# A change to a kernel

A Trainium2 kernel in raw Bass. Each change is traced through the code before it is run; then its result is given, and at the end why.

## The inputs

From the reference program:

~~~python
D_MODEL = 1024
BATCH = 1
SEQ = 512
DEPTH = 2
MEM_LEN = 256
Q_BLOCK = 128
NSA_Q_BLOCK = 32
N_BUCKETS = 32
MAX_DISTANCE = 128
RMS_EPS = 1e-6
ROPE_THETA = 10000.0
NEG_INF = -1e30
D_FF = 2816
A_HEADS = 8
A_KV = 2
A_GRP = A_HEADS // A_KV
A_DH = 64
CMP_LEN = 32
CMP_STRIDE = 16
SLC_LEN = 64
SLC_TOP = 16
WIN = 512
FORCE_BONUS = 1e3
B_HEADS = 8
B_DH = 64
IDX_HEADS = 8
IDX_DH = 32
IDX_TOPK_MAX = 256
C_HEADS = 8
C_Q_RANK = 256
C_KV_RANK = 128
C_DN = 64
C_DR = 32
C_DV = 64
D_HEADS = 4
D_DH = 64
D_DV = 128
X_HEADS = 4
X_DH = 128
N_BIAS_HEADS = A_HEADS + B_HEADS + D_HEADS
EV_SIZES = (A_HEADS * A_DH, 6 * A_KV * A_DH, 3 * A_HEADS,
            B_HEADS * B_DH, B_DH, B_DH, IDX_HEADS * IDX_DH, IDX_DH, IDX_HEADS)
EV_IN = sum(EV_SIZES)
EV_OUT = A_HEADS * A_DH + B_HEADS * B_DH
OD_SIZES = (C_Q_RANK, C_KV_RANK, C_DR, D_HEADS * 2 * D_DH, D_HEADS * 2 * D_DH, D_HEADS * D_DV)
OD_IN = sum(OD_SIZES)
OD_OUT = C_HEADS * C_DV + D_HEADS * D_DV
~~~

The reference program's inputs, by name, type and shape:

~~~text
x: float32 [1, 512, 1024]
mem: float32 [1, 256, 1024]
rel_bias_table: float32 [32, 20]
norm_pre: float32 [2, 4, 1024]
norm_post: float32 [2, 4, 1024]
mem_norm: float32 [2, 1024]
ffn_wg: float32 [2, 2, 1024, 2816]
ffn_wu: float32 [2, 2, 1024, 2816]
ffn_wd: float32 [2, 2, 2816, 1024]
ev_w_in: float32 [1, 1024, 2240]
ev_cmp_pe: float32 [1, 2, 32, 64]
ev_cmp_w: float32 [1, 2, 32, 64, 64]
ev_w_out: float32 [1, 1024, 1024]
od_w_in: float32 [1, 1024, 1952]
od_q_norm: float32 [1, 256]
od_kv_norm: float32 [1, 128]
od_w_uq: float32 [1, 256, 768]
od_w_ukv: float32 [1, 128, 1024]
od_lambda: float32 [1, 4, 64]
od_subln: float32 [1, 128]
od_w_out: float32 [1, 1024, 1024]
xa_wq: float32 [2, 1024, 512]
xa_wkv: float32 [2, 1024, 1024]
xa_wo: float32 [2, 512, 1024]
~~~

## The kernel

This version passes the check below. Parts that the changes do not touch are left out, as marked.

~~~python
import math
import numpy as np
import concourse.bass as bass
from concourse import mybir
F32, F32R, BF16, I32 = mybir.dt.float32, mybir.dt.float32r, mybir.dt.bfloat16, mybir.dt.int32
ACT, ALU = mybir.ActivationFunctionType, mybir.AluOpType
P = 128
D, T, MEM, DFF, DEPTH = 1024, 512, 256, 2816, 2
KC = D // P
NT = T // P
MT = MEM // P
FC = DFF // P
# ... lines 13 to 16 left out
CMP_LEN, CMP_STRIDE = 32, 16
N_CMP = (T - CMP_LEN) // CMP_STRIDE + 1
GC = 32
DN, DR, DV = 64, 32, 128
EPS = 1e-6
NEG = -1e30
TAKEN = -3e38
LAM_INIT = 0.8 - 0.6 * math.exp(-0.3)
LINE = T + P - 1
LINE_BYTES = 128
RSQRT_SEED = float(0x5F340000)
NEWTON_A, NEWTON_B, HALLEY = 1.5254416, -0.5250442, 0.375
# ... lines 29 to 34 stand in the diff
IDX_RING = 4
K_ORDER = (0, 2, 1, 3)
SCALE_AT, TURN_AT, OUT_AT = 3, 4, 6
DOWN_TILES = (8, 7, 7)
EV_IN, OD_IN = 19, 16
IQ, IK, VG, KB, QB, KCMP, VCMP, KS, VS, KW, VW, QA = 0, 2, 3, 4, 5, 9, 10, 11, 12, 13, 14, 15
CQ, CKV, KR, DQ, DK, DVT = 0, 2, 3, 4, 8, 12
C_ID, C_CAUSAL, C_ROPE, C_END = 0, P, P + T, P + 3 * T
G_PRE, G_POST, G_MEM, G_Q, G_KV, G_SUB = 0, 64, 128, 144, 146, 147
G_END = 148
def plan():
    units, chunks, u, c = {}, {}, 0, 0
    def add(name, nu, nc_):
# ... lines 48 to 50 left out
    def ffn(n):
        add(f"up{n}", 2 * FC, 2 * FC)
        add(f"down{n}", 3 * KC, KC)
    def cross(n):
        add(f"xkv{n}", 2 * X_HEADS, 2 * X_HEADS)
        add(f"xq{n}", X_HEADS, X_HEADS)
        add(f"xo{n}", KC // 2, KC)
    ffn(0)
    add("ev_in", EV_IN, EV_IN)
    add("ev_out", KC, KC)
# ... lines 61 to 63 left out
    add("od_in", OD_IN, OD_IN)
    add("uq", 2, C_HEADS)
    add("ukv", 1, 4)
    add("od_out", KC, KC)
# ... lines 68 to 80 left out
def build(nc, a):
# ... lines 82 to 102 left out
    h_hi = keep.put("h_hi", [P, KC, T], F32R)
    h_lo = keep.put("h_lo", [P, KC, T], F32R)
    y_ffn = Region(at_h).put("y_ffn", [P, KC, T], F32)
    r_sb = keep.put("r_tok", [P, T], F32)
    sq = [keep.put(f"sq{j}", [P, T], F32) for j in range(2)]
    sq_sum = keep.put("sq_sum", [P, T], F32)
    step = [keep.put(f"step{j}", [P, T], F32) for j in range(2)]
    gains = keep.put("gains", [P, G_END], F32)
    ident = keep.put("ident", [P, P], F32)
    ident_bf = keep.put("ident_bf", [P, P], BF16)
    columns = keep.put("columns", [P, 3], F32)
    ones, zero = columns[:, 0:1], columns[:, 1:2]
    row_ok = columns[:, 2:3]
# ... lines 116 to 119 left out
    coef = keep.put("coef", [P, 8, 2], F32)
# ... lines 121 to 201 left out
    bank = [nc.alloc_psum_tensor(f"bank{b}", [P, 512], F32) for b in range(8)]
    B_STAT, B_RT = 4, 5
# ... lines 204 to 224 left out
    def post_buf(s, c):
        return (step[0], step[1], sq[0], sq[1])[c - 4] if len(HALVED[s]) > 1 else sq[1]
    B_S = [(0, 1, 2) if n == 3 else (0, 1, 2, 5) for n in range(5)]
    sems = {}
    def sem(name):
        sems.setdefault(name, nc.alloc_semaphore(name))
        return sems[name]
# ... lines 232 to 234 left out
    split_done = sem("split_done")
    unit_done = sem("unit_done")
# ... lines 237 to 241 left out
    sq_done = sem("sq_done")
    sq_added = sem("sq_added")
    pre_added = sem("pre_added")
# ... lines 245 to 248 left out
    x_done = sem("x_done")
# ... lines 250 to 253 left out
    hi_done = sem("hi_done")
    lo_done = sem("lo_done")
# ... lines 256 to 281 left out
    q_nope = sem("q_nope")
    mla_chunk = sem("mla_chunk")
    pool_rope = sem("pool_rope")
    rope_added = sem("rope_added")
    mla_ready = sem("mla_ready")
    diff_out = sem("diff_out")
    sub_sq = sem("sub_sq")
    sub_turned = sem("sub_turned")
    sub_normed = sem("sub_normed")
# ... lines 291 to 296 stand in the diff
    aux_in = sem("aux_in")
    out_done = sem("out_done")
    ones_set = sem("ones_set")
    AUX = {"ev": 48, "mem0": 64, "od": 96, "mem1": 112}
    SQ = {}
    n_sq = n_stat = n_rs = n_rt = n_cp = 0
    for kind, k in [("pre", 0), ("post", 1), ("pre", 1), ("mem", 0), ("post", 2), ("pre", 2), ("post", 3), ("pre", 3),
                    ("post", 4), ("pre", 4), ("post", 5), ("pre", 5), ("cq", 0), ("ckv", 0), ("sub", 0), ("mem", 1),
                    ("post", 6), ("pre", 6), ("post", 7), ("pre", 7), ("post", 8)]:
        SQ[kind, k] = dict(sq=n_sq, stat=n_stat, rs=n_rs, rt=n_rt, cp=n_cp)
# ... lines 307 to 320 left out
    X0 = {s: sum((2 * KC if k in HALVED else KC) for k in range(1, s)) for s in range(9)}
# ... lines 322 to 340 left out
    def kind_of(job):
# ... lines 342 to 345 left out
        s = dict(blocks=i + 1, rows=P, w=w, mask=None, k_lo=None, scale=-DH ** -0.5)
        s.update(opens=True, closes=True, turns=True)
# ... lines 348 to 373 left out
        elif kind == "mla":
            s.update(q=mla_q[0:DN + DR, h, q], k=mla_k[0:DN + DR, h, 0:w], scale=-(DN + DR) ** -0.5,
                     v=[mla_v[:, j, P * (h // 2):P * (h // 2) + P] for j in range(i + 1)],
                     parts=[(0, w, od_causal[:, off:off + w], None)], strip=None, out=(h, slice(0, P), q))
        else:
            s.update(q=xq[:, h, q], k=xkv[:, h, :], scale=-P ** -0.5, w=MEM, blocks=MT,
                     v=[xv[:, h, j, :] for j in range(MT)], parts=[(0, MEM, zero[:, 0:1].to_broadcast([P, MEM]), None)],
# ... lines 381 to 409 left out
    def up_ready(engine, unit, k):
        if k < 3:
            engine.wait_ge(mla_chunk, 3 * unit + k + 1)
        else:
            engine.wait_ge(unit_done, UNIT["uq"] + unit + 1)
    def k_rows(n):
        e = DH * (n % 2)
        return ev[e:e + DH, (KS, KW)[n // 2], :]
    def q_head(g):
        chunk, e = q_chunk(g), DH * (g % 2)
        other = DH - e
        return ev[e:e + DH, chunk, :], q_st[g % 4][e:e + DH, :], q_st[g % 4][other:other + DH, :]
# ... lines 422 to 430 stand in the diff
                sp.dma_start(x[:, c, :], a["x"][:, c, :]).then_inc(x_in[c], 16)
            def stream(u0, n, source, first=0, cols=KC * P):
                for k in range(first, n):
                    if (n - k) % R == 0:
                        break
                    if u0 + k >= R:
                        sp.wait_ge(split_done, u0 + k - R + 1)
                    load((u0 + k) % R, source(k), cols)
# ... lines 439 to 441 left out
                with sp.Fori(0, loops) as i:
                    for b in range(R):
                        sp.wait_ge(split_done, R * i + u0 + k + b - R + 1)
                        load((u0 + k + b) % R, source(R * i + k + b), cols)
            def ffn(f):
                first = 0
                if f == 0:
                    for k in range(R):
# ... lines 450 to 455 stand in the diff
                with sp.Fori(0, KC // R) as i:
                    for b in range(3 * R):
                        n, part = b // 3, b % 3
                        at, t = P * sum(DOWN_TILES[:part]), P * DOWN_TILES[part]
                        sp.wait_ge(split_done, 3 * R * i + u0 + b - R + 1)
                        load((u0 + b) % R, a["w_down"][f, R * i + n][:, at:at + t], t)
            ffn(0)
            stream(UNIT["ev_in"], EV_IN, lambda k: a["w_ev_in"][k])
# ... lines 464 to 476 left out
            for half, t in enumerate(HALF):
                for c in range(0, KC, 2):
                    sp.wait_ge(x_done, X0[8] + KC * half + c + 2)
                    sp.dma_start(a["out"][:, c:c + 2, t], x[:, c:c + 2, t]).then_inc(out_done, 16)
            sp.wait_ge(out_done, 16 * KC)
            sp.wait_ge(lines_out, 32)
        @block.gpsimd
        def _(pool):
            pool.memset(ones[:], 1.0).then_inc(ones_set, 1)
            pool.memset(zero[:], 0.0).then_inc(ones_set, 1)
            pool.memset(table[:], NEG).then_inc(ones_set, 1)
            def split(j, cols, u, loaded, free):
                pool.wait_ge(raw_loaded[j], loaded)
                if free is not None:
                    pool.wait_ge(unit_done, free)
                pool.sem_inc(slot_taken, 1)
                pool.tensor_scalar(w_hi[j][:, 0:cols], raw[j][:, 0:cols], 1.0, 0.0, ALU.mult, ALU.add).then_inc(hi_split, 1)
                pool.wait_ge(hi_split, u + 1)
                pool.tensor_tensor(w_lo[j][:, 0:cols], raw[j][:, 0:cols], w_hi[j][:, 0:cols].bitcast(F32),
                                   ALU.subtract).then_inc(split_done, 1)
# ... lines 497 to 509 left out
            def pre_norm(s):
                for c in range(1, KC):
                    pool.wait_ge(sq_done, SQ["pre", s]["sq"] + c + 1)
                    if c > 1:
                        pool.wait_ge(pre_added, PRE_ADD[s] + c - 1)
                    pool.tensor_tensor(sq_sum[:], sq_sum[:], pre_square(s, c), ALU.add).then_inc(pre_added, 1)
            def pre_norm_halves(s):
                n = PRE_ADD[s]
                for half, last in enumerate((KC - 1, POOL_LAST)):
                    total = sq_sum[:, HALF[half]]
                    for c in range(1, last + 1):
                        pool.wait_ge(sq_done, SQ["pre", s]["sq"] + KC * half + c + 1)
                        if c > 1:
                            pool.wait_ge(pre_added, n)
                        pool.tensor_tensor(total, total, sq_slot(KC * half + c), ALU.add).then_inc(pre_added, 1)
# ... lines 525 to 540 left out
            def q_parts(k0, k1):
# ... lines 542 to 544 left out
                for k in range(k0, k1):
# ... lines 546 to 552 left out
                    pool.tensor_scalar(hi, src, 1.0, 0.0, ALU.mult, ALU.add).then_inc(q_hi_done, 1)
                    pool.wait_ge(q_hi_done, k + 1)
                    pool.tensor_tensor(lo, src, hi.bitcast(F32), ALU.subtract).then_inc(q_lo_done, 1)
                    pool.wait_ge(q_lo_done, k + 1)
            def cmp_tokens(n):
# ... lines 558 to 566 left out
                pool.tensor_tensor(cmp_x[DH * odd:DH * odd + DH, kv, :, g, :], blocks, pe_, ALU.add).then_inc(cmp_x_done, 1)
                pool.wait_ge(cmp_x_done, n + 1)
            def k_low():
                for k, n in enumerate(K_ORDER):
                    pool.wait_ge(k_hi_done, 2 * n + 2)
                    e = slice(DH * (n % 2), DH * (n % 2) + DH)
                    for half in range(2):
                        pool.tensor_tensor(k_st[n][1][DH * half:DH * half + DH, :], k_rows(n),
                                           k_st[n][0][e, :].bitcast(F32), ALU.subtract).then_inc(k_lo_pool, 1)
                        pool.wait_ge(k_lo_pool, 2 * k + half + 1)
            def kb_low():
                pool.wait_ge(k_hi_done, 9)
                pool.tensor_tensor(k_st[4][1][:], ev[:, KB, :], k_st[4][0][:].bitcast(F32), ALU.subtract).then_inc(k_lo_pool, 1)
                pool.wait_ge(k_lo_pool, 9)
            def even_projection():
# ... lines 582 to 584 left out
                for k in range(R, EV_IN):
                    straight(UNIT["ev_in"] + k)
                    if k >= EV_IN - 4:
                        pool.wait_ge(split_done, UNIT["ev_in"] + k + 1)
# ... lines 589 to 597 left out
            for n in range(2):
                if n == 1:
# ... lines 600 to 604 left out
                    pool.wait_ge(split_done, UNIT["ukv"] + 1)
                    pool.wait_ge(chunk_out, CHUNK["uq"] + 2)
                    for k in range(4):
                        rows = slice(DR * k, DR * k + DR)
                        pool.tensor_tensor(mla_q[DN:DN + DR, k, :], rope_x[0][rows, :], rope_x[1][rows, :],
                                           ALU.add).then_inc(pool_rope, 1)
# ... lines 611 to 617 left out
        def _(pe):
            def product(b, j, tile, hi, lo, first, last, n=T, at=0):
                w, out = slice(P * tile, P * tile + P), bank[b][:, at:at + n]
                pe.matmul(out, w_hi[j][:, w], hi, start=first, stop=False)
                pe.matmul(out, w_hi[j][:, w], lo, start=False, stop=False)
                return pe.matmul(out, w_lo[j][:, w], hi, start=False, stop=last)
            def chunk_of_unit(u, c, j, b, hi, lo, n=T):
                pe.wait_ge(split_done, u + 1)
# ... lines 626 to 628 left out
                mm.then_inc(unit_done, 1)
# ... lines 630 to 651 left out
            def half_sums(s, half):
                key, first = ("post", s), HALVED[s][0]
                pe.wait_ge(sq_added, ADD[key] + first - 1)
                pe.wait_ge(sq_done, SQ[key]["sq"] + first + (half + 1) * len(HALVED[s]) - half)
# ... lines 656 to 671 left out
            def post_norm(s, fill=None):
# ... lines 673 to 676 left out
                sums(sq_sum, NT, True, False)
                pe.wait_ge(sq_done, SQ[key]["sq"] + KC)
                sums(sq[1], NT, False, True).then_inc(stat_done, 1)
# ... lines 680 to 682 left out
            def spare_unit(name):
                u, c0 = UNIT[name] + R, CHUNK[name]
                pe.wait_ge(split_done, u + 1)
                pe.wait_ge(chunk_out, c0)
                for c in range(KC):
                    mm = product(bank_of(name, R), u % R, c, h_hi[:, c, :], h_lo[:, c, :], c == 0, c == KC - 1)
                mm.then_inc(unit_done, 1)
            def pre_norm(s, name):
                key, u0, c0 = ("pre", s), UNIT[name], CHUNK[name]
                for t in range(2 * KC + LAG[-1]):
                    for k in range(R):
                        i = t - LAG[k]
                        if not 0 <= i < 2 * KC:
                            continue
                        half, c = divmod(i, KC)
                        if k == 0:
                            pe.wait_ge(hi_done, SPLIT[f"pre{s}"] + i + 1)
                            pe.wait_ge(lo_done, SPLIT[f"pre{s}"] + i + 1)
                        if i == 0:
                            pe.wait_ge(split_done, u0 + k + 1)
                            pe.wait_ge(chunk_out, c0 if len(HALVED[s]) == 1 and k >= 2 else c0 - R + k + 1)
                        mm = product((c0 + k) % R, (u0 + k) % R, c, h_hi[:, c, HALF[half]], h_lo[:, c, HALF[half]],
                                     c == 0, c == KC - 1, T // 2, T // 2 * half)
                        if i == 2 * KC - 1:
                            mm.then_inc(unit_done, 1)
                    if t == 1:
                        half_sums(s, 1)
                    if t == 6:
                        turn_half(s, 1)
                    if t == 2 * KC:
                        pe.wait_ge(pre_added, PRE_ADD[s + 1])
                        sums(sq_sum, NT, True, False)
                        pe.wait_ge(sq_done, SQ[key]["sq"] + 2 * KC)
                        for c in range(POOL_LAST + 1, KC):
                            for j in range(2):
                                mm = pe.matmul(bank[B_STAT][:, 2 + j:3 + j], sq_slot(KC + c)[:, P * j:P * j + P], ones[:],
                                               start=False, stop=c == KC - 1, skip_group_check=True)
                        mm.then_inc(stat_done, 1)
                turn_r(key, NT)
                spare_unit(name)
            def pre_norm_by_halves(s, name):
                key, u0, c0 = ("pre", s), UNIT[name], CHUNK[name]
                for half in range(2):
                    for k in range(R):
                        if half == 0:
                            pe.wait_ge(split_done, u0 + k + 1)
                            pe.wait_ge(chunk_out, c0 + k - R + 1)
                        for c in range(4 * half, 4 * half + 4):
                            pe.wait_ge(lo_done, SPLIT[f"pre{s}"] + c + 1)
                            mm = product((c0 + k) % R, (u0 + k) % R, c, h_hi[:, c, :], h_lo[:, c, :], c == 0, c == KC - 1)
                        if half:
                            mm.then_inc(unit_done, 1)
                            if k == 1:
                                pe.wait_ge(pre_added, PRE_ADD[s + 1])
                                sums(sq_sum, NT, True, True).then_inc(stat_done, 1)
# ... lines 738 to 758 stand in the diff
            def ffn(s, f):
                if s:
                    pre_norm(s, f"up{f}")
                else:
                    first_pre_norm()
                chunks(f"up{f}", 2 * FC, R + 1, h_hi, h_lo)
                name = f"down{f}"
                u0, c0 = UNIT[name], CHUNK[name]
                for n in range(KC - 1):
                    for part, tiles in enumerate(DOWN_TILES):
                        u, k0 = u0 + 3 * n + part, sum(DOWN_TILES[:part])
                        pe.wait_ge(split_done, u + 1)
# ... lines 771 to 774 left out
                        for k in range(k0, k0 + tiles):
                            mm = product(bank_of(name, n), u % R, k - k0, act_hi[:, k, :], act_lo[:, k, :],
                                         k == 0, k == FC - 1)
                        mm.then_inc(unit_done, 1)
                for half, t in enumerate(HALF):
                    pe.wait_ge(chunk_out, c0 + (KC - 1 if half else KC - R))
                    for part, tiles in enumerate(DOWN_TILES):
                        u, k0 = u0 + 3 * (KC - 1) + part, sum(DOWN_TILES[:part])
                        pe.wait_ge(split_done, u + 1)
                        for k in range(k0, k0 + tiles):
                            mm = product(bank_of(name, KC - 1, half), u % R, k - k0, act_hi[:, k, t], act_lo[:, k, t], k == 0, k == FC - 1,
# ... lines 786 to 788 left out
                            if half == 1 and k == k0 + tiles - 1:
                                mm.then_inc(unit_done, 1)
# ... lines 791 to 797 left out
            def turn_rows(key, k, src, tiles):
                n = TURN[key] + k
                for i in range(tiles):
                    mm = pe.transpose(bank[B_T[n % 2]][:, P * i:P * i + P], src[:, P * i:P * i + P], ident[:])
                mm.then_inc(turned, 1)
            def attention(phase, hooks={}):
# ... lines 804 to 806 left out
                def logit(s):
# ... lines 808 to 813 left out
                    if phase == 2 and s == 3:
                        pe.wait_ge(lo_done, SPLIT["ckv"] + 1)
# ... lines 816 to 843 left out
                def output(s):
# ... lines 845 to 850 left out
                    if chunk >= 2 and info["opens"] and tokens.start == 0 and features.start == 0:
                        if phase == 2:
                            pe.wait_ge(sub_sq, chunk - 1)
                        else:
                            pe.wait_ge(lo_done, SPLIT[OUT_KEY[phase]] + chunk - 1)
# ... lines 856 to 870 left out
            def out_projection(name, s, mem):
# ... lines 872 to 880 left out
                def fill(share):
                    if share == 0:
                        pe.wait_ge(lo_done, SPLIT[f"mem{mem}"] + KC)
# ... lines 884 to 888 left out
            def even_mixer(s):
                pre_norm(s, "ev_in")
                c0 = CHUNK["ev_in"]
                def half_chunk(c, part):
                    u, b = UNIT["ev_in"] + c, c0 + c
                    if part == 0:
                        pe.wait_ge(split_done, u + 1)
# ... lines 896 to 898 left out
                    if part:
                        mm.then_inc(unit_done, 1)
# ... lines 901 to 938 left out
                pe.wait_ge(lo_done, SPLIT["ev_o"] + KC)
                out_projection("ev_out", s, 0)
            def cross(s, n):
# ... lines 942 to 951 left out
                pe.wait_ge(lo_done, SPLIT[f"xo{n}"] + X_HEADS)
                for c in range(R):
                    pe.wait_ge(split_done, u0 + c // 2 + 1)
# ... lines 955 to 958 left out
                    if c % 2:
                        mm.then_inc(unit_done, 1)
                for half, t in enumerate(HALF):
                    for c in range(R, KC):
                        pe.wait_ge(split_done, u0 + c // 2 + 1)
# ... lines 964 to 969 left out
                        mm.then_inc(half_done if half == 0 or c % 2 == 0 else unit_done, 1)
# ... lines 971 to 974 left out
            def odd_mixer(s):
# ... lines 976 to 978 left out
                pe.wait_ge(sq_done, SQ["cq", 0]["sq"] + 2)
                sums(sq[0], NT, True, False)
                sums(sq[1], NT, False, True).then_inc(stat_done, 1)
                chunks("od_in", 12, 8, h_hi, h_lo)
                turn_r(("cq", 0), NT)
                pe.wait_ge(sq_done, SQ["ckv", 0]["sq"] + 1)
                sums(sq[0], NT, True, True).then_inc(stat_done, 1)
# ... lines 986 to 996 left out
                for h in range(D_HEADS):
                    for i in range(NT):
                        n = NT * h + i
                        mm = pe.matmul(bank[B_STAT][:, n:n + 1], diff_sq[:, h, P * i:P * i + P], ones[:],
# ... lines 1001 to 1004 left out
                pe.wait_ge(lo_done, SPLIT["ckv"] + 1)
                def up_queries(unit):
                    pe.wait_ge(split_done, uq + unit + 1)
                    for m_ in range(4):
                        for k in range(2):
                            mm = product((c0 + m_) % R, (uq + unit) % R, 2 * m_ + k, cq_hi[:, k, :], cq_lo[:, k, :],
                                         k == 0, k == 1)
                        mm.then_inc(*((mla_chunk, 1) if m_ < 3 else (unit_done, 1)))
                up_queries(0)
                pe.wait_ge(split_done, ukv + 1)
# ... lines 1015 to 1025 left out
                for m_ in range(4):
                    mm = product((c0 + m_) % R, jv, m_, ckv_hi[:], ckv_lo[:], True, True)
                    mm.then_inc(*((mla_chunk, 1) if m_ < 3 else (unit_done, 1)))
# ... lines 1029 to 1033 left out
                def turn_sub(h):
                    if h:
                        pe.wait_ge(sub_normed, h)
                    for i in range(NT):
                        r = rs[:, 3, NT * h + i:NT * h + i + 1].to_broadcast([P, P])
                        mm = pe.transpose(bank[B_RT][:, P * i:P * i + P], r, ident[:])
                    mm.then_inc(sub_turned, 1)
                attention(3, {SUB_AT * (h + 1): lambda h=h: turn_sub(h) for h in range(D_HEADS)})
                pe.wait_ge(lo_done, SPLIT["od_o"] + C_HEADS)
# ... lines 1043 to 1055 left out
            cross(6, 1)
            ffn(7, 3)
        @block.scalar
        def _(act):
            def pre_norm_parts(s):
                def square(c):
                    ring = len(pre_ring(s))
                    if c > ring:
# ... lines 1064 to 1076 stand in the diff
                    if i == 5:
                        act.wait_ge(stat_done, SQ["post", s]["stat"] + 2)
                    if half and c >= 2:
                        act.wait_ge(pre_added, PRE_ADD[s] + c - 1)
                    act.activation(sq_slot(i), x[:, c, HALF[half]], ACT.Square).then_inc(sq_done, 1)
                for i in range(2 * KC):
                    half, c = divmod(i, KC)
                    t, g = HALF[half], G_PRE + KC * s + c
                    if i == (3 if len(HALVED[s]) == 1 else 1):
                        last_half(s, name, y, KC - 1)
                    act.wait_ge(x_done, X0[s] + i + 1)
                    act.activation(hi_copy, x[:, c, t], ACT.Copy, scale=gains[:, g:g + 1]).then_inc(hi_copied, 1)
                    act.activation(h_hi[:, c, t], x[:, c, t], ACT.Copy, scale=gains[:, g:g + 1]).then_inc(hi_done, 1)
                    square(i)
                pre_norm_r(s)
            def first_half(s, name, y, c):
                src = bank[bank_of(name, c)][:, HALF[0]]
                act.wait_ge(half_done, HALF0[s] + c - HALVED[s][0] + 1)
                act.activation(post_buf(s, c)[:, HALF[0]], src, ACT.Square).then_inc(sq_done, 1)
                act.activation(y[:, c, HALF[0]], src, ACT.Copy).then_inc(half_copied, 1)
            def last_half(s, name, y, c):
                src = bank[bank_of(name, c, 1)][:, HALF[1]]
                if c % 2:
                    act.wait_ge(unit_done, UNIT[name] + (3 * KC if len(HALVED[s]) == 1 else c // 2 + 1))
                else:
                    act.wait_ge(half_done, HALF0[s] + 4 + (c - 4) // 2 + 1)
                act.activation(post_buf(s, c)[:, HALF[1]], src, ACT.Square).then_inc(last_sq if c == KC - 1 else sq_done, 1)
                act.activation(y[:, c, HALF[1]], src, ACT.Copy).then_inc(chunk_out, 1)
            def pre_norm_r(s):
                act.wait_ge(r_turned, SQ["pre", s]["rt"] + 1)
                act.activation(r_sb[:], bank[B_RT][:], ACT.Copy).then_inc(r_copied, 1)
            def pre_norm(s):
                pre_norm_parts(s)
                pre_norm_r(s)
            def squares(s, name, y, n0=0, n1=KC):
                key = ("post", s)
                last_unit = UNIT[name] + LAST_UNITS[name.rstrip("0123")]
                for c in range(n0, n1):
                    src = y[:, c, :]
                    if c == KC - 1:
                        act.wait_ge(unit_done, last_unit)
# ... lines 1118 to 1122 left out
                    act.activation((sq_sum if c == 0 else sq[c % 2])[:], src, ACT.Square).then_inc(sq_done, 1)
# ... lines 1124 to 1143 left out
            def copy_rows(key, k, dst, tiles):
# ... lines 1145 to 1147 left out
                act.activation(dst, src, ACT.Copy).then_inc(rows_done, 1)
# ... lines 1149 to 1160 left out
            def attention(phase, hooks={}):
# ... lines 1162 to 1180 left out
                def copy(s):
# ... lines 1182 to 1189 left out
                    act.activation(probTs[t % N_PROBT][0:info["rows"], 0:w], bank[B_T[t % 2]][0:info["rows"], 0:w],
                                   ACT.Copy).then_inc(probT_copied, 1)
                def output_leaves(s):
# ... lines 1193 to 1195 left out
                    if phase == 2:
                        act.activation(diff_o[:, f, :], src[:], ACT.Copy).then_inc(diff_out, 1)
                        act.activation(diff_sq[:, f, :], src[:], ACT.Square).then_inc(sub_sq, 1)
                    else:
                        rows, chunk = out_rows(phase, f)
                        act.activation(h_hi[rows, chunk, :], src[rows, :], ACT.Copy).then_inc(hi_done, 1)
# ... lines 1202 to 1210 left out
            def memory(n, split_key):
                act.wait_ge(lo_done, SPLIT[split_key] + KC)
                act.dma_start(mem_sb[:], a["mem"]).then_inc(aux_in, 16)
                act.wait_ge(aux_in, AUX[f"mem{n}"])
                for c in range(KC):
                    g = G_MEM + KC * n + c
                    act.activation(mem_hi[:, c, :], mem_sb[:, c, :], ACT.Copy, scale=gains[:, g:g + 1]).then_inc(hi_done, 1)
                    if c >= 3:
                        act.wait_ge(sq_added, ADD["mem", n] + c - 2)
                    act.activation((mem_sum if c == 0 else mem_sq[c % 2])[:], mem_sb[:, c, :],
                                   ACT.Square).then_inc(sq_done, 1)
            def memory_r(n):
                act.wait_ge(r_turned, SQ["mem", n]["rt"] + 1)
                act.activation(r_mem[:], bank[B_RT][:, 0:MEM], ACT.Copy).then_inc(r_copied, 1)
            def even_mixer(s):
# ... lines 1226 to 1228 left out
                act.dma_start(ev_causal[:], a["consts"][:, C_CAUSAL:C_CAUSAL + T]).then_inc(aux_in, 16)
# ... lines 1230 to 1234 left out
                act.activation(gates[:], ev_v[:, 2, :, DH:DH + 3 * A_HEADS], ACT.Exp, scale=-1.0).then_inc(gate_exp, 1)
# ... lines 1236 to 1243 left out
                def k_high(n):
                    for half in range(2):
                        act.activation(k_st[n][0][DH * half:DH * half + DH, :], k_rows(n), ACT.Copy).then_inc(k_hi_done, 1)
# ... lines 1247 to 1254 left out
                act.activation(k_st[4][0][:], ev[:, KB, :], ACT.Copy).then_inc(k_hi_done, 1)
# ... lines 1256 to 1261 left out
                for g in range(2):
                    act.activation(kc[DH * g:DH * g + DH, GC * g:GC * g + N_CMP], bank[4][0:DH, N_CMP * g:N_CMP * g + N_CMP],
                                   ACT.Copy).then_inc(rows_done, 1)
                act.wait_ge(cmp_done, 2)
                act.activation(vcT[:], bank[5][0:DH, 0:2 * N_CMP], ACT.Copy).then_inc(rows_done, 1)
                act.wait_ge(cmp_done, 3)
                for g in range(2):
                    cols = slice(DH * g, DH * g + DH)
                    act.activation(vc[GC * g:GC * g + N_CMP, cols], bank[4][0:N_CMP, P + DH * g:P + DH * g + DH],
                                   ACT.Copy).then_inc(rows_done, 1)
# ... lines 1272 to 1276 left out
            def cross(s, n):
                pre_norm(s)
# ... lines 1279 to 1282 left out
            def odd_mixer(s):
# ... lines 1284 to 1286 left out
                for k in range(2):
                    act.wait_ge(chunk_out, c0 + CQ + k + 1)
                    act.activation(sq[k][:], od[:, CQ + k, :], ACT.Square).then_inc(sq_done, 1)
                act.wait_ge(stat_done, SQ["cq", 0]["stat"] + 1)
                act.activation(sq[0][:], od[:, CKV, :], ACT.Square).then_inc(sq_done, 1)
                for k in range(2):
                    act.wait_ge(mla_ready, k + 1)
                    act.activation(cq_hi[:, k, :], od[:, CQ + k, :], ACT.Copy).then_inc(hi_done, 1)
# ... lines 1295 to 1297 left out
                act.activation(ckv_hi[:], od[:, CKV, :], ACT.Copy).then_inc(hi_done, 1)
                attention(2)
                act.wait_ge(logit_done, JOB0[3])
                act.dma_start(rope_t[:], a["consts"][:, C_ROPE:C_END].rearrange("p (k t) -> p k t", k=2)).then_inc(aux_in, 16)
                act.dma_start(od_causal[:], a["consts"][:, C_CAUSAL:C_CAUSAL + T]).then_inc(aux_in, 16)
                b0 = CHUNK["uq"]
                for k in range(4):
                    up_ready(act, 1, k)
                    src = bank[(b0 + k) % R]
                    act.activation(mla_q[0:DN, 2 * k, :], src[0:DN, :], ACT.Copy).then_inc(q_nope, 1)
                    act.activation(mla_q[0:DN, 2 * k + 1, :], src[DN:P, :], ACT.Copy).then_inc(chunk_out, 1)
                act.wait_ge(krope_done, 1)
                for i in range(NT):
                    act.activation(mla_v[:, i, :], bank[4 + i][:], ACT.Copy).then_inc(q_nope, 1)
                for k in range(4):
                    up_ready(act, 2, k)
                    act.activation(mla_k[0:DN, 2 * k, :], bank[(b0 + k) % R][0:DN, :], ACT.Copy).then_inc(q_nope, 1)
                def sub_high(h):
                    act.wait_ge(sub_normed, h + 1)
                    act.activation(h_hi[:, 4 + h, :], diff_o[:, h, :], ACT.Copy).then_inc(sub_hi, 1)
                attention(3, hooks={SUB_AT * (h + 1) + 2: lambda h=h: sub_high(h) for h in range(D_HEADS)})
                act.wait_ge(sub_lo, D_HEADS)
                memory(1, "od_o")
                squares(s + 1, "od_out", od_y, 0, 5)
# ... lines 1322 to 1332 stand in the diff
            act.wait_ge(rows_done, 2)
            act.dma_start(lines_dram, lines[:]).then_inc(lines_out, 16)
# ... lines 1335 to 1340 stand in the diff
            act.dma_start(line_rows, rows).then_inc(lines_out, 16)
            ffn(0, 0)
            even_mixer(1)
            cross(2, 0)
            ffn(3, 1, ("xo0", x_y))
            ffn(4, 2, ("down1", y_ffn))
            odd_mixer(5)
            cross(6, 1)
            ffn(7, 3, ("xo1", x_y))
        @block.vector
        def _(dve):
# ... lines 1352 to 1357 left out
            def rsqrt_op(k, d, at=0, w=NT):
                y0, y1, t_sb, y = (rs[:, j, at:at + w] for j in range(4))
                stat = bank[B_STAT][:, at:at + w]
                value, part, t = (bank[B_STAT][:, 64 + 16 * j + at:64 + 16 * j + at + w] for j in range(3))
                if k not in (0, 7):
                    dve.wait_ge(dve_done, rs_at[0])
                if k == 0:
                    ins = dve.tensor_scalar(value, stat, 1.0 / d, EPS, ALU.mult, ALU.add)
                elif k == 1:
                    ins = dve.tensor_scalar(y0.bitcast(I32), value.bitcast(I32), -0.5, RSQRT_SEED, ALU.mult, ALU.add)
                elif k == 2:
                    ins = dve.scalar_tensor_tensor(part, value, HALLEY * NEWTON_B, y0, ALU.mult, ALU.mult)
                elif k == 3:
                    ins = dve.tensor_tensor(t, part, y0, ALU.mult)
                elif k == 4:
                    ins = dve.scalar_tensor_tensor(y1, t, HALLEY * NEWTON_A, y0, ALU.add, ALU.mult)
                elif k == 5:
                    ins = dve.scalar_tensor_tensor(part, value, HALLEY ** -2, y1, ALU.mult, ALU.mult)
                elif k == 6:
                    ins = dve.tensor_tensor(t, part, y1, ALU.mult)
                elif k == 7:
                    ins = dve.tensor_tensor(t_sb, part, y1, ALU.mult)
                elif k == 8:
                    ins = dve.scalar_tensor_tensor(part, t, -10.0 / 3.0, t_sb, ALU.add, ALU.mult)
                else:
                    dve.scalar_tensor_tensor(y, part, 5.0, y1, ALU.add, ALU.mult).then_inc(rsqrt_done, 1)
# ... lines 1384 to 1391 left out
            def pre_norm(s, c):
                g = G_PRE + KC * s + c
                dve.wait_ge(hi_done, SPLIT[f"pre{s}"] + c + 1)
                dve.scalar_tensor_tensor(h_lo[:, c, :], x[:, c, :], gains[:, g:g + 1], h_hi[:, c, :].bitcast(F32),
                                         ALU.mult, ALU.subtract).then_inc(lo_done, 1)
# ... lines 1397 to 1399 left out
            def seam(s, y, mem=None):
                rsqrt(("post", s), NT, D)
                dve.wait_ge(r_turned, SQ["post", s]["rt"] + 1)
                def scaled(c):
                    g = G_POST + KC * (s - 1) + c
                    if c >= 2:
                        dve.wait_ge(x_done, X0[s] + c - 1)
                    dve.scalar_tensor_tensor(bank[B_STEP[c % 2]][:], y[:, c, :], gains[:, g:g + 1], bank[B_RT][:],
                                             ALU.mult, ALU.mult).then_inc(dve_done, 1)
                    n_small[0] += 1
                scaled(0)
                for c in range(KC):
                    dve.wait_ge(dve_done, n_small[0])
                    dve.tensor_tensor(x[:, c, :], x[:, c, :], bank[B_STEP[c % 2]][:], ALU.add).then_inc(x_done, 1)
# ... lines 1414 to 1422 left out
            def seam_halves(s, name, y):
# ... lines 1424 to 1434 left out
                def scaled(i):
# ... lines 1436 to 1443 left out
                    dve.scalar_tensor_tensor(scaled_y[i % 2], y[:, c, t], gains[:, g:g + 1], r_half[half],
                                             ALU.mult, ALU.mult).then_inc(dve_done, 1)
                    n_small[0] += 1
                def add(i):
# ... lines 1448 to 1450 left out
                    dve.tensor_tensor(x[:, c, t], x[:, c, t], scaled_y[i % 2], ALU.add).then_inc(x_done, 1)
                def low(i):
# ... lines 1453 to 1455 left out
                    dve.scalar_tensor_tensor(h_lo[:, c, t], x[:, c, t], gains[:, g:g + 1], hi_copy.bitcast(F32),
                                             ALU.mult, ALU.subtract).then_inc(lo_done, 1)
# ... lines 1458 to 1469 left out
            def leave(name, c, unit, dst, r):
                dve.wait_ge(unit_done, UNIT[name] + unit)
                b = bank_of(name, c)
                dve.tensor_tensor(dst, bank[b][:, 0:r.shape[-1]], r, ALU.mult).then_inc(chunk_out, 1)
            def add_square(s, c):
                key = ("post", s)
                dve.wait_ge(sq_done, SQ[key]["sq"] + c + 1)
                if c > 1:
                    dve.wait_ge(sq_added, ADD[key] + c - 1)
                dve.tensor_tensor(sq_sum[:], sq_sum[:], sq[c % 2][:], ALU.add).then_inc(sq_added, 1)
            def halved_chunks(s, name, y, unit_of):
                first = HALVED[s][0]
                for c in range(first):
                    if c >= 2:
                        add_square(s, c - 1)
                    dve.wait_ge(unit_done, UNIT[name] + unit_of(c))
                    dve.tensor_copy(y[:, c, :], bank[bank_of(name, c)][:]).then_inc(chunk_out, 1)
                add_square(s, first - 1)
            def output_chunks(s, name, y, unit_of, c0=0, c1=KC):
                key = ("post", s)
                for c in range(c0, c1):
                    if c >= 2:
                        add_square(s, c - 1)
                    dve.wait_ge(unit_done, UNIT[name] + unit_of(c))
                    if c == KC - 1:
                        dve.wait_ge(sq_done, SQ[key]["sq"] + KC)
# ... lines 1496 to 1532 left out
            def attention(phase, hooks={}):
# ... lines 1534 to 1557 left out
                def scale(s):
                    j, info, prob = j0 + s, infos[s], probs_of(phase, s)
                    dve.wait_ge(coef_done, j + 1)
                    if phase == 2 and info["turns"]:
# ... lines 1562 to 1564 left out
                        dve.scalar_tensor_tensor(prob[:, 0:w], prob[:, 0:w], coef[:, j % 8, 0:1],
                                                 probs_of(phase, s - 1)[:, 0:w], ALU.mult, ALU.add).then_inc(scaled, 1)
# ... lines 1567 to 1574 left out
                def low(s):
                    f = infos[s]["out"][0]
                    rows, chunk = out_rows(phase, f)
                    dve.wait_ge(hi_done, SPLIT[OUT_KEY[phase]] + f + 1)
                    dve.tensor_tensor(h_lo[rows, chunk, :], bank[B_O[f % 2]][rows, :], h_hi[rows, chunk, :].bitcast(F32),
                                      ALU.subtract).then_inc(lo_done, 1)
# ... lines 1581 to 1590 left out
            def even_mixer(s):
# ... lines 1592 to 1609 left out
                for k in range((NT - 1) * IDX_HEADS):
# ... lines 1611 to 1619 left out
                    dve.scalar_tensor_tensor(sc, relu[k % IDX_RING][:, 0:w], ev_v[:, 2, i, 88 + h:89 + h],
                                             sc if h else ev_causal[:, off:off + w], ALU.mult,
                                             ALU.add).then_inc(idx_added, 1)
# ... lines 1623 to 1638 left out
                for i, (_, sc) in enumerate(tiles_):
                    dve.wait_ge(dve_done, n_small[0] - NT + 2 + i)
                    dve.tensor_scalar(taken_mask[:, i, 0:P * (i + 2)], sc, TAKEN / 2, NEG, ALU.is_gt,
                                      ALU.mult).then_inc(mask_done, 1)
# ... lines 1643 to 1658 left out
            def odd_mixer(s):
# ... lines 1660 to 1664 left out
                for key, d, cs, g0, lo in ((("cq", 0), 2 * P, (CQ, CQ + 1), G_Q, (cq_lo[:, 0, :], cq_lo[:, 1, :])),
# ... lines 1666 to 1669 left out
                    for k, c in enumerate(cs):
                        dve.scalar_tensor_tensor(od[:, c, :], od[:, c, :], gains[:, g0 + k:g0 + k + 1], bank[B_RT][:],
                                                 ALU.mult, ALU.mult).then_inc(mla_ready, 1)
                    for k, c in enumerate(cs):
                        hi = cq_hi[:, k, :] if key[0] == "cq" else ckv_hi[:]
                        dve.wait_ge(hi_done, SPLIT[key[0]] + k + 1)
                        dve.tensor_tensor(lo[k], od[:, c, :], hi.bitcast(F32), ALU.subtract).then_inc(lo_done, 1)
# ... lines 1677 to 1680 left out
                small(dve.tensor_tensor(step[1][e, :], od[0:DR, KR, :], rope_t[0:DR, 0, :], ALU.mult))
                small(dve.tensor_tensor(step[0][e, :], od[DR:2 * DR, KR, :], rope_t[DR:2 * DR, 1, :], ALU.mult))
                dve.tensor_tensor(step[1][e, :], step[1][e, :], step[0][e, :], ALU.add).then_inc(krope_done, 1)
                for k in range(4):
                    up_ready(dve, 0, k)
                    dve.tensor_tensor(rope_x[k][:], bank[(CHUNK["uq"] + k) % R][:], rope_t[:, k % 2, :],
                                      ALU.mult).then_inc(chunk_out, 1)
                dve.wait_ge(chunk_out, CHUNK["uq"] + 4)
                for k in range(4):
                    rows = slice(DR * k, DR * k + DR)
                    dve.tensor_tensor(mla_q[e, 4 + k, :], rope_x[2][rows, :], rope_x[3][rows, :], ALU.add).then_inc(rope_added, 1)
# ... lines 1692 to 1696 left out
                def norm_sub(h):
                    dve.wait_ge(sub_turned, h + 1)
                    dve.wait_ge(diff_out, h + 1)
                    dve.scalar_tensor_tensor(diff_o[:, h, :], diff_o[:, h, :], lam[:, 5:6], bank[B_RT][:],
                                             ALU.mult, ALU.mult).then_inc(sub_normed, 1)
                def sub_low(h):
                    dve.wait_ge(sub_hi, h + 1)
                    dve.tensor_tensor(h_lo[:, 4 + h, :], diff_o[:, h, :], h_hi[:, 4 + h, :].bitcast(F32),
                                      ALU.subtract).then_inc(sub_lo, 1)
# ... lines 1706 to 1709 left out
                output_chunks(s + 1, "od_out", od_y, lambda c: c + 1, 0, R)
                rsqrt(("mem", 1), MT, D)
                output_chunks(s + 1, "od_out", od_y, lambda c: c + 1, R, KC)
                dve.wait_ge(r_copied, SQ["mem", 1]["cp"] + 1)
                seam(s + 1, od_y, 1)
            dve.wait_ge(start_in, 16 * 3)
            for k in range(2):
                dve.tensor_tensor_reduce(out=lam_pr[:, k, :], in0=lam_in[:, 2 * k, :], in1=lam_in[:, 2 * k + 1, :],
# ... lines 1718 to 1733 stand in the diff
            for at_, to in ((0, 1), (3, 5), (7, 8)):
                half = gains[:, G_POST + KC * at_:G_POST + KC * to]
                small(dve.tensor_scalar(half, half, 0.5, None, ALU.mult))
            dve.wait_ge(lines_out, 16)
            ffn(0, 0)
            even_mixer(1)
            cross(2, 0)
            ffn(3, 1)
# ... lines 1742 to 1745 left out
def constants():
    c = np.zeros((P, C_END), np.float32)
    c[:, C_ID:C_ID + P] = np.eye(P)
# ... lines 1749 to 1756 left out
    row_ok = (np.arange(P) >= CMP_LEN - 1).astype(np.float32).reshape(P, 1)
# ... lines 1758 to 1764 left out
    return c, onehot, row_ok
# ... lines 1766 to 1769 left out
def kernel(x, mem, rel_bias_table, norm_pre, norm_post, mem_norm, ffn_wg, ffn_wu, ffn_wd,
# ... lines 1771 to 1774 left out
    consts, onehot, row_ok = constants()
    ins = {"consts": consts, "onehot": onehot, "row_ok": row_ok}
# ... lines 1777 to 1780 left out
    ins["gains"] = np.concatenate([vectors(norm_pre), vectors(norm_post), vectors(mem_norm), vectors(od_q_norm),
# ... lines 1782 to 1824 left out
~~~

## The check

Each version is built for the chip and then run in the instruction-level simulator with its race detector on. The run must end, and the outputs must be finite and agree with the reference within bounds. A version can fail by a data race, a semaphore race, a deadlock, NaN or inf, wrong values, a read of memory that it has not written, or a refusal by the build. The simulator fills memory that was never written with NaN and refuses most reads of bytes that still belong to an earlier tile. The race detector takes semaphore waits and drains, with what follows from them, as order. Queue order serves between TensorE's matmuls and transposes, except in the row-tile case below; on another engine it does not order a compute instruction's write after an earlier compute instruction's read, whatever the distance. It also counts as data races, when nothing orders them, two engines on one PSUM bank and 32-partition quadrant, reads included; two matmuls from different row tiles of one tiling mode into one bank and quadrant; and two Pool instructions in which different Q7 cores both read or both write the same 16 partitions, the cores being counted from each operand's start partition. A wait on an engine's compute instruction covers its earlier compute instructions. Most reads of SBUF or PSUM bytes last written under another tensor's name are refused, padding included.

## Change 1, to the kernel above

~~~diff
--- before.py
+++ after.py
@@ -29,6 +29,8 @@
 R = 4
 HALF = (slice(0, T // 2), slice(T // 2, T))
 LAG = (0, 0, 2, 5)
+FIRST_LAG = (0, 3, 5, 7)
+FIRST_SUMS, FIRST_TURN = 9, 11
 HALVED = {1: (7,), 3: (4, 5, 6, 7), 4: (7,), 5: (7,), 7: (4, 5, 6, 7), 8: (7,)}
 POOL_LAST = 5
 N_LOGIT, N_PROB, N_PROBT = 3, 5, 3
@@ -291,6 +293,8 @@
     sub_hi = sem("sub_hi")
     sub_lo = sem("sub_lo")
     const_in = sem("const_in")
+    gains_in = sem("gains_in")
+    first_hi = sem("first_hi")
     x_in = [sem(f"x_in{c}") for c in range(KC)]
     start_in = sem("start_in")
     lines_out = sem("lines_out")
@@ -422,9 +426,6 @@
     with nc.Block() as block:
         @block.sync
         def _(sp):
-            sp.dma_start(ident[:], a["consts"][:, C_ID:C_ID + P]).then_inc(const_in, 16)
-            sp.dma_start(gains[:], a["gains"]).then_inc(const_in, 16)
-            sp.dma_start(row_ok[:], a["row_ok"]).then_inc(const_in, 16)
             def load(j, src, cols):
                 sp.dma_start(raw[j][:, 0:cols], src).then_inc(raw_loaded[j], 16)
             def load_x(c):
@@ -450,6 +451,8 @@
                         load(k, a["w_up"][0, k], KC * P)
                         for c in range(4 * k, 4 * k + 4) if k < 2 else ():
                             load_x(c)
+                    sp.dma_start(ident[:], a["consts"][:, C_ID:C_ID + P]).then_inc(const_in, 16)
+                    sp.dma_start(row_ok[:], a["row_ok"]).then_inc(const_in, 16)
                     first = R
                 stream(UNIT[f"up{f}"], 2 * FC, lambda k: a["w_up"][f, k], first)
                 u0 = UNIT[f"down{f}"]
@@ -738,21 +741,24 @@
                             if k == 2:
                                 turn_r(key, NT)
             def first_pre_norm():
-                pe.wait_ge(split_done, 1)
-                for c in range(KC):
-                    pe.wait_ge(lo_done, c + 1)
-                    mm = product(0, 0, c, h_hi[:, c, :], h_lo[:, c, :], c == 0, c == KC - 1)
-                mm.then_inc(unit_done, 1)
-                for k in range(1, R):
-                    if k == 2:
+                for t in range(KC + FIRST_LAG[-1]):
+                    for k in range(R):
+                        c = t - FIRST_LAG[k]
+                        if not 0 <= c < KC:
+                            continue
+                        if k == 0:
+                            pe.wait_ge(hi_done, c + 1)
+                            pe.wait_ge(lo_done, c + 1)
+                        if c == 0:
+                            pe.wait_ge(split_done, k + 1)
+                        mm = product(k, k, c, h_hi[:, c, :], h_lo[:, c, :], c == 0, c == KC - 1)
+                        if c == KC - 1:
+                            mm.then_inc(unit_done, 1)
+                    if t == FIRST_SUMS:
                         pe.wait_ge(pre_added, 7)
                         sums(sq_sum, NT, True, True).then_inc(stat_done, 1)
-                    pe.wait_ge(split_done, k + 1)
-                    for c in range(KC):
-                        mm = product(k, k, c, h_hi[:, c, :], h_lo[:, c, :], c == 0, c == KC - 1)
-                    mm.then_inc(unit_done, 1)
-                    if k == 2:
-                        pe.wait_ge(const_in, 48)
+                    if t == FIRST_TURN:
+                        pe.wait_ge(const_in, 32)
                         turn_r(("pre", 0), NT)
                 pe.wait_ge(rows_done, 2)
                 spare_unit("up0")
@@ -1064,13 +1070,25 @@
                         act.wait_ge(pre_added, PRE_ADD[s] + c - ring)
                     act.activation(pre_square(s, c), x[:, c, :], ACT.Square).then_inc(sq_done, 1)
                 for c in range(KC):
-                    if s:
-                        act.wait_ge(x_done, X0[s] + c + 1)
-                    else:
-                        act.wait_ge(x_in[c], 16)
+                    act.wait_ge(x_done, X0[s] + c + 1)
                     g = G_PRE + KC * s + c
                     act.activation(h_hi[:, c, :], x[:, c, :], ACT.Copy, scale=gains[:, g:g + 1]).then_inc(hi_done, 1)
                     square(c)
+            def first_norm_parts():
+                for c in range(KC):
+                    copy = bank[(B_STAT, B_RT)[c % 2]]
+                    act.wait_ge(x_in[c], 16)
+                    if c >= 2:
+                        act.wait_ge(lo_done, c - 1)
+                    g = G_PRE + c
+                    act.activation(copy[:].bitcast(F32R), x[:, c, :], ACT.Copy, scale=gains[:, g:g + 1]).then_inc(first_hi, 1)
+                    act.activation(h_hi[:, c, :], x[:, c, :], ACT.Copy, scale=gains[:, g:g + 1]).then_inc(hi_done, 1)
+                for c in range(KC):
+                    if c in (1, 2):
+                        act.wait_ge(lo_done, KC if c == 1 else KC - 1)
+                    if c >= 3:
+                        act.wait_ge(pre_added, c - 2)
+                    act.activation((bank[(B_STAT, B_RT)[c % 2]] if c else sq_sum)[:], x[:, c, :], ACT.Square).then_inc(sq_done, 1)
             def pre_norm_halves(s, name, y):
                 def square(i):
                     half, c = divmod(i, KC)
@@ -1322,11 +1340,13 @@
                 memory_r(1)
                 squares(s + 1, "od_out", od_y, 5, KC)
             act.wait_ge(ones_set, 3)
+            act.dma_start(gains[:], a["gains"]).then_inc(gains_in, 16)
             act.dma_start(onehot[:], a["onehot"]).then_inc(start_in, 16)
             act.dma_start(table[0:BUCKETS, :], a["table"]).then_inc(start_in, 16)
             act.dma_start(lam_in[:], a["lam"].partition_broadcast(P)).then_inc(start_in, 16)
-            act.wait_ge(const_in, 48)
-            pre_norm_parts(0)
+            act.activation(coef[:, 0, 0:1], zero, ACT.Copy)
+            act.wait_ge(gains_in, 16)
+            first_norm_parts()
             act.wait_ge(turned, 1)
             act.activation(lines[:, 0:512], bank[6][0:BIAS_HEADS, :], ACT.Copy).then_inc(rows_done, 1)
             act.activation(lines[:, 512:LINE + 1], bank[7][0:BIAS_HEADS, 0:LINE + 1 - 512], ACT.Copy).then_inc(rows_done, 1)
@@ -1335,6 +1355,7 @@
             pre_norm_r(0)
             act.wait_ge(dve_done, 2)
             act.activation(lam[:, 3:5], lam[:, 1:3], ACT.Exp).then_inc(lam_exp, 1)
+            act.wait_ge(const_in, 32)
             act.activation(ident_bf[:], ident[:], ACT.Copy).then_inc(lam_exp, 1)
             act.wait_ge(lines_out, 16)
             rows = bass.AP(lines_dram.tensor, 0, [[LINE + 1, BIAS_HEADS], [0, P], [1, LINE + 1]])
@@ -1718,16 +1739,19 @@
                                          scale=1.0, scalar=0.0, op0=ALU.mult, op1=ALU.add,
                                          accum_out=lam[:, 1 + k:2 + k]).then_inc(dve_done, 1)
                 n_small[0] += 1
-            dve.wait_ge(const_in, 48)
+            dve.wait_ge(gains_in, 16)
             for c in range(KC):
-                dve.wait_ge(x_in[c], 16)
-                pre_norm(0, c)
-                if c:
-                    dve.wait_ge(sq_done, c + 1)
-                    if c > 1:
-                        dve.wait_ge(pre_added, c - 1)
-                    dve.tensor_tensor(sq_sum[:], sq_sum[:], sq[c % 2][:], ALU.add).then_inc(pre_added, 1)
+                copy = bank[(B_STAT, B_RT)[c % 2]]
+                dve.wait_ge(first_hi, c + 1)
+                dve.scalar_tensor_tensor(h_lo[:, c, :], x[:, c, :], gains[:, G_PRE + c:G_PRE + c + 1], copy[:],
+                                         ALU.mult, ALU.subtract).then_inc(lo_done, 1)
+            for c in range(1, KC):
+                dve.wait_ge(sq_done, c + 1)
+                if c > 1:
+                    dve.wait_ge(pre_added, c - 1)
+                dve.tensor_tensor(sq_sum[:], sq_sum[:], bank[(B_STAT, B_RT)[c % 2]][:], ALU.add).then_inc(pre_added, 1)
             pre_norm_r(0)
+            dve.wait_ge(const_in, 32)
             dve.wait_ge(lam_exp, 1)
             small(dve.tensor_scalar(lam[:, 0:1], lam[:, 4:5], lam[:, 3:4], LAM_INIT, ALU.subtract, ALU.subtract))
             small(dve.tensor_scalar(lam[:, 5:6], gains[:, G_SUB:G_SUB + 1], 1.0 - LAM_INIT, None, ALU.mult))
~~~

### Trace

1. Hunks in order.
 - Constants FIRST_LAG (0, 3, 5, 7), FIRST_SUMS 9 and FIRST_TURN 11.
 - New semaphores `gains_in` and `first_hi`.
 - SP no longer starts with the ident, gains and row_ok DMAs.
 - SP issues ident and row_ok after the first R weight loads and the x loads, so `const_in` now totals 32.
 - TensorE `first_pre_norm` becomes a skewed loop over banks 0 to 3, with the sums (bank 4) at t = 9 and the turn (bank 5) at t = 11.
 - ScalarE `pre_norm_parts` always waits on `x_done`.
 - New `first_norm_parts` puts copies and squares in banks 4 and 5.
 - ScalarE start issues the gains DMA, adds an activation into `coef[:, 0, 0:1]`, and waits `gains_in`.
 - ScalarE waits `const_in` 32 before `ident_bf`.
 - VectorE computes the eight low parts from banks 4 and 5, then makes seven additions from them, and waits `const_in` 32 after `pre_norm_r(0)`.

2. DMA counts. ident and row_ok give 16 + 16 = 32, and the printed waits on TensorE, ScalarE and VectorE are all 32, so each asks for both DMAs in full. The Trainium skill on DMA warns that partial counts on a shared semaphore prove nothing; 32 is the full total. gains gives 16 on its own semaphore, waited at 16 by both ScalarE and VectorE. Any other `const_in` wait would sit in omitted lines; none is printed.

3. Can the late ident DMA be blocked? The visible `load(k, ...)` and `load_x(c)` for k = 0..3 carry no printed slot wait. k = 0 loads x 0..3 and k = 1 loads x 4..7. ident follows before `stream`, whose first wait is for a split. Nothing cyclic appears.

4. Does VectorE read x before it lands? Its `x_in` wait is gone. It waits `first_hi` c+1, raised by the ScalarE activation that follows `act.wait_ge(x_in[c], 16)`. For c = 0 that is 1, for c = 7 it is 8. The order passes through ScalarE's own wait, and an instruction's completion increment covers its input. VectorE's `gains_in` wait covers the gains column. Closed.

5. Copies in banks 4 and 5.
 - c = 0 writes bank 4 and c = 1 writes bank 5.
 - c = 2 writes bank 4 after `lo_done` 1, when VectorE has finished c = 0.
 - c = 5 writes bank 5 after `lo_done` 4, past VectorE's c = 3.
 - c = 7 writes bank 5 after `lo_done` 6, past c = 5.
 - While ScalarE writes c, VectorE can be only on c-1, in the other bank.
 - VectorE reads chunk c after `first_hi` c+1.
 The Trainium skill on PSUM counts ScalarE and VectorE in one bank and quadrant as a collision even at different addresses; the alternation and the waits keep them apart.

6. Operand legality. The F32R view of a bank is a 4-byte write. VectorE takes x from SBUF, a pointer scalar from SBUF, and one tensor from PSUM, within the one-PSUM-input rule. The bank is read as F32 under the same tensor name. The subtraction takes the rounded copy while TensorE uses `h_hi`; both come from the same activation with the same input, scale and output type, so hi + lo still rebuilds the product. `pre_norm_halves` pairs `hi_copy` and `h_hi` likewise.

7. Squares.
 - c = 0 writes `sq_sum`.
 - c = 1 waits `lo_done` 8 and writes bank 5, whose last reader was low part 7.
 - c = 2 waits `lo_done` 7, already met, and writes bank 4, last read by low part 6.
 - c = 3 waits `pre_added` 1, so addition 1 has left bank 5.
 - c = 4 waits `pre_added` 2 and uses bank 4.
 - c = 7 waits `pre_added` 5, so addition 5 has left bank 5, and addition 6 uses bank 4.
 VectorE addition c waits `sq_done` c+1 and, from c = 2, `pre_added` c-1, which also orders the in-place `sq_sum`. The first addition's `sq_done` 2 covers the `sq_sum` write, an earlier instruction on the same engine. No bank is shared at once, and the totals 8 and 7 match what is waited for.

8. Is there a cycle between low parts and squares? VectorE runs all eight low parts with only `first_hi` waits. ScalarE's copies need only earlier `lo_done` values. ScalarE then needs `lo_done` 8, which VectorE supplies before its first `sq_done` wait. No cycle.

9. TensorE loop: t runs 0 to 14.
 - t = 0: k = 0, c = 0, waits hi 1, lo 1, split 1.
 - t = 3: k = 1 starts with split 2 and reads c = 0, already waited for.
 - t = 7: k = 0 finishes c = 7; k = 1 does 4, k = 2 does 2, k = 3 does 0 with split 4.
 - t = 10, 12, 14: k = 1, 2, 3 finish.
 `unit_done` rises in unit order at t = 7, 10, 12 and 14. The open accumulation groups lie in four different banks, so no start flag clears another's bits. The splits of the first four slots need only their loads, and later splits need `unit_done`, which rises from t = 7; TensorE never waits beyond split 4 here.

10. Sums at t = 9 wait `pre_added` 7. At that point squares 6 (bank 4) and 7 (bank 5) have been both written and read, so ScalarE and VectorE have left both banks. That count depends on nothing TensorE does later. The turn at t = 11 waits 32 for ident and writes bank 5, free for the same reason; `turn_r`'s own waits are omitted but its helper is unchanged. `pre_norm_r` then reads bank 5 after `r_turned`.

11. Added `coef` write. `zero` is set by Pool and `ones_set` 3 is waited. Shapes are [P,1] on both sides. It has no increment, but many ScalarE increments follow it, and the attention's real writer of `coef`, on either engine, comes after waits that descend from those. It is not left unordered. The value is overwritten before a meaningful read, since `scale` waits `coef_done`.

12. Waits removed with the old blocks. `sq[c % 2]` is no longer used at the start; later squares write it before reading. Gain halving touches only G_POST columns, while the first norm reads G_PRE columns, and the `gains_in` wait precedes the halving. x is written first by the later seam, whose statistics descend from TensorE's waits on `hi_done`, `lo_done` 8 and `pre_added` 7, covering both engines' x reads. row_ok readers come after the engines' `const_in` waits, or after TensorE's turn that depends on one. `lam_exp` 1 is reached after the turn, which needs from VectorE nothing later than `pre_norm_r(0)`, and that sits ahead of VectorE's `lam_exp` wait.

13. Weighing: no fault was found in the printed lines. The riskiest new access is ScalarE's square 1 into bank 5 over VectorE's last low-part read; `act.wait_ge(lo_done, KC if c == 1 else KC - 1)` closes it, and `pe.wait_ge(pre_added, 7)` closes the handover to TensorE. The remaining risk is an omitted `const_in` or gains user. The forecast is a pass.

Verdict before the run: it passes the check (chance of passing: 85 in 100).

### Result

The version passed the check. It also gave the right result on a Trainium2 chip.

## Why change 1 passed

A near version failed with a data race:

~~~text
RaceCondition: Single-core race (core 0)
READ(h_hi_62) without proper synchronization with prior op WRITE(h_hi_62) which is Activation instruction #7, but this READ is only synchronized with Activation instructions through #6.
Prior Instruction I-12404 : ACT Activation out=[dt.float32r@h_hi_62_set:[[4096, 128], [1, 512]]] in=[dt.float32@x_res_49_set:[[4096, 128], [1, 512]], 0, dt.float32@gains_71_set:[[148, 128], [1, 1]], 0] func=ActivationFunctionType.Copy  update:S[hi_done]++1
[cut]
~~~

From that version to this one:

~~~diff
--- before.py
+++ after.py
@@ -748,4 +748,5 @@
                             continue
                         if k == 0:
+                            pe.wait_ge(hi_done, c + 1)
                             pe.wait_ge(lo_done, c + 1)
                         if c == 0:
~~~

The easiest place to break is TensorE's read of `h_hi`. ScalarE now writes two copies per chunk: first the one in bank 4 or 5 with `.then_inc(first_hi, 1)`, then `h_hi[:, c, :]` with `.then_inc(hi_done, 1)`. VectorE's low part waits only `dve.wait_ge(first_hi, c + 1)` and subtracts `copy[:]`, so `lo_done` c+1 proves the bank copy of chunk c and nothing about `h_hi` of that chunk. Before the change, `pre_norm(0, c)` waited `hi_done` and read `h_hi`, so TensorE's lone `lo_done` wait implied both. In this version `pe.wait_ge(hi_done, c + 1)` restores that order. Banks k = 1 to 3 read the same chunk later on TensorE, behind the same wait.

The near version lacks exactly that line. Its message names a READ of `h_hi_62` synchronized with Activation instructions only through #6, while the write with `update:S[hi_done]++1` is #7. #6 is likely the bank copy of the same chunk, and the read likely TensorE's first product; the message names neither. The deciding rule comes from the check and the message: a wait on an engine's compute instruction covers its earlier compute instructions, not the next.

The trace in hindsight. The forecast was right. Step 9 recorded the deciding wait ("waits hi 1, lo 1, split 1"), and steps 4 and 5 showed that VectorE follows `first_hi`, but no step joined them to say that `lo_done` no longer covers `h_hi`. Step 13 named another access as the riskiest, one that `lo_done` 8 does close. Steps 10, 11 and 12 leaned on left-out lines, for `turn_r`'s waits, the real writers of `coef`, the readers of `row_ok` and the later uses of `sq`; step 2 left other `const_in` waits open. The pass settles these doubts for the simulator, and the chip run gave the right result.

To carry over. When a consumer is moved from one buffer to an earlier-written copy of it, check each third engine that used the consumer's semaphore as proof that the original buffer was written; it needs a wait that covers that later write, such as its own wait on it.
